# A change to a kernel

A Trainium2 kernel in raw Bass. Each change is traced through the code before it is run; then its result is given, and at the end why.

## The inputs

From the reference program:

~~~python
D_MODEL = 2048
BATCH = 1
SEQ = 256
DEPTH = 2
N_EVEN = (DEPTH + 1) // 2
N_ODD = DEPTH // 2
GLA_HEADS = 4
GLA_DK = 128
GLA_DV = 256
GLA_GATE_RANK = 16
GLA_TAU = 16.0
GLA_CHUNK = 64
DIL_PAIRS = ((128, 1), (512, 4), (2048, 16))
DIL_GROUPS = len(DIL_PAIRS)
DIL_HEADS = 4
DIL_HEAD_DIM = 128
DIL_BLOCK = 128
MLSTM_HEADS = 4
MLSTM_DQK = 128
MLSTM_DV = 256
MLSTM_CONV = 4
MLSTM_CHUNK = 64
MLA_HEADS = 8
MLA_Q_RANK = 512
MLA_KV_RANK = 512
MLA_NOPE = 128
MLA_ROPE = 64
MLA_DV = 128
ROPE_THETA = 10000.0
ATTN_BLOCK = 128
FFN_HIDDEN = -((-8 * D_MODEL) // (3 * 256)) * 256
DEEPNORM_ALPHA = (2.0 * DEPTH) ** 0.25
DEEPNORM_BETA = (8.0 * DEPTH) ** -0.25
GLA_QK_W = GLA_HEADS * GLA_DK
GLA_V_W = GLA_HEADS * GLA_DV
DIL_W = DIL_GROUPS * DIL_HEADS * DIL_HEAD_DIM
EVEN_SPLITS = (GLA_QK_W, GLA_QK_W, GLA_V_W, GLA_GATE_RANK, GLA_V_W, DIL_W, DIL_W, DIL_W)
EVEN_IN = sum(EVEN_SPLITS)
EVEN_OUT = GLA_V_W + DIL_HEADS * DIL_HEAD_DIM
MQK_W = MLSTM_HEADS * MLSTM_DQK
def setup_inputs(seed=0):
    out = dict(first_inputs(seed))
    for name, value in second_inputs(seed + 1).items():
        if name != "x":
            out[name + "_2"] = value
    return out
def setup_inputs(seed=0):
    import zlib
    import numpy as np
    out = dict(_drawn_inputs(seed))
    spreads = {}
    factors = {'even_gla_bg': 6.011,
     'even_gla_norm_g': 8.0,
     'odd_conv_b': 8.0,
     'odd_mlstm_bi': 64.0,
     'odd_mlstm_norm_g': 111.268,
     'odd_mla_qnorm_g': 8.0,
     'odd_mla_kvnorm_g': 8.0,
     'ssm_lam_re_2': 200.0,
     'ssm_lam_im_2': 36.944,
     'ssm_log_dt_2': 42.504,
     'ssm_b_re_2': 51.008,
     'ssm_b_im_2': 51.752,
     'ssm_c_re_2': 50.016,
     'ssm_c_im_2': 51.064,
     'b_glu_2': 2.671,
     'na_rpb_2': 2.883}
    for name, (base, spread) in spreads.items():
        noise = np.random.default_rng([zlib.crc32(name.encode()), seed]).standard_normal(out[name].shape)
        drawn = base * np.exp(spread * noise) if base else spread * noise
        out[name] = __import__('jax').numpy.asarray(drawn.astype(out[name].dtype))
    for name, factor in factors.items():
        out[name] = (out[name] * factor).astype(out[name].dtype)
    return out
~~~

## The kernel

This version passes the check below. Parts that the changes do not touch are left out, as marked.

~~~python
from collections import Counter
from contextlib import ExitStack, contextmanager
import math
import numpy as np
import concourse.bass as bass
from concourse import mybir
F32 = mybir.dt.float32
F32R = mybir.dt.float32r
I32 = mybir.dt.int32
ACT = mybir.ActivationFunctionType
ALU = mybir.AluOpType
AX_X = mybir.AxisListType.X
P = 128
TOK = 256
TT = TOK // P
D = 2048
KT_D = D // P
BLK = 512
# ... lines 19 to 21 left out
CHUNK = 64
# ... lines 23 to 36 left out
class Count:
# ... lines 38 to 40 left out
        self.per = {}
        self.end = 0
        self.base = 0
        self.side = None
# ... lines 45 to 47 left out
    def stage(self, side):
        self.base, self.side = self.n["unit"], side
        self.base_block = self.n["block"] + 4
    def beside(self):
        if self.side is not None:
            self.side(self.n["unit"] - self.base - 1)
    def until(self, unit):
        return self.now("unit", unit - self.n["unit"])
    def freed(self, block):
        v = block // 2 + 1
        return v if self.i is None else v + self.i * (self.per["block"] // 2)
# ... lines 59 to 75 left out
def units_of(kts, cols):
    most = max(1, UNIT // cols)
    n = -(-kts // most)
    size = -(-kts // n)
    return [(k, min(size, kts - k)) for k in range(0, kts, size)]
def build(nc, A, out, upto=99):
    ctx = ExitStack()
    base = -(-nc.sbuf_base // 64) * 64
# ... lines 84 to 93 left out
    SCR = 20480
    aT_hi = at("act_hi", SCR, [P, KT_D, TOK], F32R)
    aT_lo = at("act_lo", SCR + 4096, [P, KT_D, TOK], F32R)
    hT_hi = at("hid_hi", SCR + 8192, [P, 8, TOK], F32R)
    hT_lo = at("hid_lo", SCR + 10240, [P, 8, TOK], F32R)
# ... lines 99 to 104 left out
    def scr(off, shape, dt=F32):
        n_view[0] += 1
        assert off + int(np.prod(shape[1:])) <= 12288
        return at(f"scratch_{n_view[0]}", SCR + off, shape, dt)
# ... lines 109 to 117 left out
    lo_ready = sem("lo_ready")
    w_used = sem("w_used")
    acc_free = [sem("acc_free0"), sem("acc_free1")]
# ... lines 121 to 136 left out
    def unit_load(sp, c, src, cols):
# ... lines 138 to 140 left out
        if u >= RAW_SLOTS:
            sp.wait_ge(lo_ready, c.now("unit", 1 - RAW_SLOTS))
# ... lines 143 to 149 left out
    def unit_hi(act, c, size):
        u = c.n["unit"]
        act.wait_ge(landed[u % RAW_SLOTS], c.now("unit", RAW_SLOTS, RAW_SLOTS, 16))
        if u >= SPLIT_SLOTS:
            act.wait_ge(w_used, c.now("unit", 1 - SPLIT_SLOTS))
        nc.scalar.copy(w_hi[:, u % SPLIT_SLOTS, :size], raw[:, u % RAW_SLOTS, :size]).then_inc(hi_ready, 1)
        c.n["unit"] += 1
    def unit_lo(dve, c, size):
        u = c.n["unit"]
        dve.wait_ge(hi_ready, c.now("unit", 1))
# ... lines 160 to 162 left out
    def block_split(one, eng, c, kts, cols, between=None):
        us = units_of(kts, cols)
        for j, (_, nk) in enumerate(us):
            if between is not None and j == (len(us) + 1) // 2:
                between()
                between = None
            one(eng, c, nk * cols)
            c.beside()
        c.end = c.n["unit"]
        c.n["block"] += 1
        if between is not None:
            between()
    def block_mm(pe, c, kts, cols, hi, lo, k0=0, stands=None):
        b = c.n["block"]
        pair = b % 2
        if b >= 2:
            pe.wait_ge(acc_free[pair], c.freed(b - 2))
        for k, nk in units_of(kts, cols):
            s = c.n["unit"] % SPLIT_SLOTS
            if stands is not None:
                stands(k // 2)
            pe.wait_ge(lo_ready, c.now("unit", 1))
            for j in range(nk):
                wh = w_hi[:, s, j * cols:(j + 1) * cols]
                wl = w_lo[:, s, j * cols:(j + 1) * cols]
                for m in range(TT):
                    ah = hi[:, k0 + k + j, m * P:(m + 1) * P]
                    al = lo[:, k0 + k + j, m * P:(m + 1) * P]
                    o = psum[:, 2 * pair + m, :cols]
                    nc.tensor.matmul(o, ah, wh, start=(k + j == 0), stop=False)
                    nc.tensor.matmul(o, ah, wl, start=False, stop=False)
                    last = nc.tensor.matmul(o, al, wh, start=False, stop=(k + j == kts - 1))
            last.then_inc(w_used, 1)
            c.n["unit"] += 1
            c.beside()
        c.n["block"] += 1
    def evac_at(eng, c, e, block, do):
        eng.wait_ge(w_used, c.base + e + 1)
# ... lines 201 to 203 left out
        last.then_inc(acc_free[pair], 1)
    def narrow_mm(pe, c, cols):
        pair = c.n["block"] % 2
        pe.wait_ge(acc_free[pair], c.freed(c.n["block"] - 2))
        o = psum[:cols, 2 * pair, :TOK]
        for k, nk in units_of(KT_D, cols):
            s = c.n["unit"] % SPLIT_SLOTS
            pe.wait_ge(lo_ready, c.now("unit", 1))
# ... lines 212 to 221 left out
    def evac(eng, c, end, block, dst, do):
        eng.wait_ge(w_used, c.until(end))
# ... lines 224 to 226 left out
        last.then_inc(acc_free[pair], 1)
# ... lines 228 to 238 left out
    def turn_take_hi(act, c, dst):
        act.wait_ge(turned, c.now("turn", 1))
        t = c.n["turn"]
        nc.scalar.copy(dst, psum[:, 4 + t % 2, :]).then_inc(turn_hi, 1)
        c.n["turn"] += 1
        c.n["split_turn"] += 1
    def turn_take_lo(dve, c, dst, hi):
        dve.wait_ge(turn_hi, c.now("split_turn", 1))
        t = c.n["turn"]
        nc.vector.tensor_tensor(dst, psum[:, 4 + t % 2, :], hi.bitcast(F32), ALU.subtract).then_inc(turn_free[t % 2], 1)
        c.n["turn"] += 1
        c.n["split_turn"] += 1
    def gained_hi(act, c, k, gain, hi=aT_hi):
        act.wait_ge(turned, c.now("turn", 1))
        t = c.n["turn"]
        for j in range(2):
            last = nc.scalar.activation(hi[:, k + j, :], psum[:, 4 + t % 2, j * TOK:(j + 1) * TOK], ACT.Copy,
                                        scale=gain[:, j:j + 1])
# ... lines 257 to 259 left out
    def gained_lo(dve, c, k, gain, hi=aT_hi, lo=aT_lo):
        dve.wait_ge(turn_hi, c.now("split_turn", 1))
        t = c.n["turn"]
        for j in range(2):
            last = nc.vector.scalar_tensor_tensor(
                out=lo[:, k + j, :], in0=psum[:, 4 + t % 2, j * TOK:(j + 1) * TOK], scalar=gain[:, j:j + 1],
                in1=hi[:, k + j, :].bitcast(F32), op0=ALU.mult, op1=ALU.subtract)
# ... lines 267 to 281 left out
    def take_act_hi(act, c, hi, kts, k0=0):
        for k in range(0, kts, 2):
            turn_take_hi(act, c, hi[:, k0 + k:k0 + k + 2, :].rearrange("p k t -> p (k t)"))
    def take_act_lo(dve, c, hi, lo, kts, k0=0):
        for k in range(0, kts, 2):
            turn_take_lo(dve, c, lo[:, k0 + k:k0 + k + 2, :].rearrange("p k t -> p (k t)"),
                         hi[:, k0 + k:k0 + k + 2, :].rearrange("p k t -> p (k t)"))
    LEAD = KT_D // 2
    LEAD_EARLY = 2
    def lead_early(one, eng, c):
        for _ in range(LEAD_EARLY):
            one(eng, c, UNIT)
    def lead_split(one, eng, c, take, prepare=None):
        if prepare is not None:
            prepare(0)
            prepare(1)
        for u in range(LEAD):
            if prepare is not None and u in (2, 4):
# ... lines 300 to 304 left out
        c.end = c.n["unit"]
        c.n["block"] += 1
    def lead_hi(act, c, gain=None, also=None):
        def take(k):
            if gain is None:
                turn_take_hi(act, c, aT_hi[:, k, :].rearrange("p k t -> p (k t)"))
            else:
                gained_hi(act, c, k.start, gain[:, k])
            if also is not None:
                also(k.start // 2)
        lead_split(unit_hi, act, c, take)
    def lead_lo(dve, c, prepare, gain=None):
        def take(k):
            if gain is None:
                turn_take_lo(dve, c, aT_lo[:, k, :].rearrange("p k t -> p (k t)"), aT_hi[:, k, :].rearrange("p k t -> p (k t)"))
            else:
                gained_lo(dve, c, k.start, gain[:, k])
        lead_split(unit_lo, dve, c, take, prepare)
    def second_block(c, e):
        first = c.base_block
        if e < 72 - 8:
            return first + (e + 16) // 8
        return first + 10 + (e - 64) // 2
    def second_stage(eng, c, one):
        block_split(one, eng, c, KT_D, BLK)
        block_split(one, eng, c, KT_D, BLK)
        for _ in range(8):
            block_split(one, eng, c, KT_D, BLK)
        for _ in range(17):
            block_split(one, eng, c, 4, BLK)
        c.side = None
    def lead_mm(pe, c, src, stands):
# ... lines 337 to 344 left out
        if b >= 2:
            pe.wait_ge(acc_free[pair], c.freed(b - 2))
        for u in range(LEAD):
# ... lines 348 to 350 left out
            pe.wait_ge(lo_ready, c.now("unit", 1))
            s = c.n["unit"] % SPLIT_SLOTS
            for j in range(2):
                wh, wl = (w[:, s, j * BLK:(j + 1) * BLK] for w in (w_hi, w_lo))
                for m in range(TT):
                    ah, al = (a[:, 2 * u + j, m * P:(m + 1) * P] for a in (aT_hi, aT_lo))
# ... lines 357 to 361 left out
            c.n["unit"] += 1
# ... lines 363 to 385 left out
    ln_vec = [[big(o, [P, D]), big(o + D, [P, D])] for o in (12544, 10784, 10912, 10240)]
# ... lines 387 to 417 left out
    def block_at(c, e):
        return c.base_block + sum(e >= end for end in c.ends)
    def mixer_stage(c, side, ends):
        c.stage(side)
        c.base -= LEAD
        c.base_block = c.n["block"] - 1
        c.ends = ends
    def taken(eng, c, e):
        b = block_at(c, e)
        eng.wait_ge(acc_free[b % 2], c.freed(b))
    def mixer_splits(one, eng, c, blocks):
        for kts, cols in blocks:
            block_split(one, eng, c, kts, cols)
# ... lines 431 to 497 left out
    def latent_item(i):
        h, m = i // 2, i % 2
        q, nk, r = slice(m * P, (m + 1) * P), P * (m + 1), slice(64 * (h % 2), 64 * (h % 2) + 64)
        return {"i": i, "n": 8 + i, "sc": l_sc, "pt": l_pt, "stat": l_stat, "cols": nk,
                "pairs": [(lqT[:, h, q], lkT[:, h, :nk]), (lqrT[r, h // 2, q], lkrT[r, :nk])],
                "add": mla_mask[:, 128:256] if m == 0 else mla_mask[:, :], "scale": 192 ** -0.5,
# ... lines 504 to 515 left out
    vs = [big(13312, [P, TT, BLK]), big(6144, [P, TT, BLK]), mv]
    acc = [big(o, [P, TT, BLK]) for o in (11264, 12288, 13312, 5120)]
    acc_last = big(4096, [P, TT, BLK])
    zeros = big(6144, [P, 256])
    y_ssm = big(14336, [P, TT, BLK])
    t_glu = big(15360, [P, TT, BLK])
    mix_post = big(16384, [P, D])
    b_glu = big(18432, [P, 512])
    mlp_post = big(2048, [P, D])
    dump = scr(0, [P, TT, D])
    GJ = 32
    T4 = 4
    NCH = TOK // T4
    par = big(19456, [P, 22, GJ])
    bst = big(2048, [P, 2, 6144])[:, :, 0:2048].rearrange("p r (n s e) -> p r n s e", s=T4, e=16)
    braw = big(4096, [P, 2, GJ, 16])
    bbar = big(5120, [P, 2, GJ, 16])
    coef = [big(o, [P, 2, GJ, 16]) for o in (4096, 10240)]
    part_a = big(6144, [P, 2, GJ, 16])
# ... lines 535 to 542 left out
    ux = scr(8192, [NCH, GJ, T4, 16])
    hs = scr(8192, [P, NCH, 2, GJ])
# ... lines 545 to 562 left out
    acc_y = big(4096, [P, TT, D])
    SEC_COLS = [3072, 0, 1024, 2048, 512, 1536, 2560, 3584]
    def sec_item(i):
        g, h, m = i // 8, i % 8 // 2, i % 2
        q = slice(m * P, (m + 1) * P)
        return {"i": i, "n": 24 + i, "sc": n_sc, "pt": n_pt, "stat": n_stat, "cols": TOK,
                "pairs": [(qT[g][:, h, q], kT[g][:, h, :])], "add": bias[:, i % 4, :] if g < 2 else zeros[:], "scale": 1.0,
# ... lines 570 to 594 left out
    def item_act(act, c, it):
        i, n, cols = it["i"], it["n"], it["cols"]
        least, total, _ = item_stat(it)
        def exp():
            act.wait_ge(att_scaled, n + 1)
            of = it["sc"][:, i % 2, :cols]
            nc.scalar.activation(of, of, ACT.Exp, bias=least, scale=-1.0, accum_out=total).then_inc(att_exped, 1)
# ... lines 602 to 606 left out
    def item_dve(dve, c, it):
        i, n, cols = it["i"], it["n"], it["cols"]
        least, total, inv = item_stat(it)
        def scale():
# ... lines 611 to 613 left out
            nc.vector.tensor_tensor_reduce(it["sc"][:, i % 2, :cols], psum[:, 6, 0:cols], it["add"], -it["scale"], 3e38,
# ... lines 615 to 618 left out
            nc.vector.tensor_scalar(it["out"], psum[:, 7, 0:P], inv, None, ALU.mult).then_inc(att_done, 1)
        return scale, finish
    def sec_starts(v):
        return {**{31 + i: i for i in range(8)}, **{54 + i: 8 + i for i in range(8)}, **{68 + i: 16 + i for i in range(8)}}.get(v)
    def ffn(which):
        if which < 2:
# ... lines 625 to 631 stand in the diff
    def fused(E, link, out, in0, scalar, in1, op0, op1, tmp):
        if tmp is None:
            return E.scalar_tensor_tensor(out=out, in0=in0, scalar=scalar, in1=in1, op0=op0, op1=op1)
        link(E.tensor_scalar(tmp, in0, scalar, None, op0))
        return E.tensor_tensor(out, tmp, in1, op1)
    def turns_of(E, link, ang_, whole, turn_, tmp=None):
# ... lines 638 to 648 left out
    def ssm_tables(pool, pc):
# ... lines 650 to 680 left out
        first, second = slice(0, 64), slice(64, 128)
        pool.wait_ge(ready("ssm_b"), 16 * 8)
        src = braw
        for k in range(T4):
            dst = coef[k % 2] if k else bbar
            times(dst, src, 0 if k else 2, 1 if k else 4, (ALU.subtract, ALU.add))
            for ri in range(2):
                G.tensor_copy(bst[first, ri, :, T4 - 1 - k, :], dst[first, ri, :, :])
# ... lines 689 to 694 left out
        for k in range(T4):
            dst = coef[k % 2]
            times(dst, src, 0, 1, (ALU.add, ALU.subtract))
            for ri in range(2):
                G.tensor_copy(cout[first, ri, :, k, :], dst[first, ri, :, :])
# ... lines 700 to 703 left out
    block = ctx.enter_context(nc.Block())
    @block.sync
    def _(sp):
        c = Count()
        def hidden(which):
            w1, w2, n, cols, kts = ffn(which)
            def step(ch, first=False):
                for col in cols(ch):
                    block_load(sp, c, w1, 0, KT_D, col, BLK)
                if not first:
                    for j in range(4):
                        block_load(sp, c, w2, (ch - 1) * kts * P, kts, j * BLK, BLK)
            step(0, True)
            step(1)
            at_ch = 2
            for trips in loops_of(which, n):
                if at_ch > 2:
                    step(at_ch)
                    at_ch += 1
# ... lines 723 to 728 stand in the diff
        for k, nk in units_of(KT_D, BLK):
            if k % 4 == 0:
                for m in range(TT):
                    col = slice(k * P, (k + 4) * P)
                    sp.dma_start(x[:, m, col], A["x"][0, m * P:(m + 1) * P, col]).then_inc(ready(f"x_in{k // 4}"), 16)
# ... lines 734 to 738 left out
        for row, kts in ((0, 8), (1024, 4)):
# ... lines 740 to 758 left out
        if upto >= 5:
            block_load(sp, c, A["w_mem_kv_2"][0], 0, KT_D, 0, BLK)
            block_load(sp, c, A["w_mem_kv_2"][0], 0, KT_D, BLK, BLK)
            def beside_loads(u):
# ... lines 763 to 769 left out
                if i is not None:
# ... lines 771 to 773 left out
            c.stage(beside_loads)
# ... lines 775 to 784 left out
            c.stage(None)
# ... lines 786 to 794 left out
    def _(pool):
# ... lines 796 to 802 left out
        for dst, src in ((wg2[:], A["even_gla_wg2"][0]), (gla_bg[:], A["l_gla_bg"]), (restart[:], A["c_restart"]),
                         (chunk_pred[:], A["c_chunk_pred"]), (dil_mask[:], A["c_dil_mask"])):
# ... lines 805 to 807 left out
        def vectors(n, which, layer):
            name = f"vec{n}"
            spread(ln_vec[n][0][:], A[f"{which}_g"][layer:layer + 1, :]).then_inc(ready(name), 16)
            spread(ln_vec[n][1][:], A[f"{which}_b"][layer:layer + 1, :]).then_inc(ready(name), 16)
# ... lines 812 to 890 left out
    def _(act):
# ... lines 892 to 894 left out
        def blocks_only(n, kts):
            for _ in range(n):
                block_split(unit_hi, act, c, kts, BLK)
        def layer_norm(n):
            if upto > n:
                lead_early(unit_hi, act, c)
# ... lines 901 to 904 left out
        def square_quarter(src, q, away=dump):
            for m in range(TT):
                col = slice(q * BLK, (q + 1) * BLK)
                last = A_(away[:, m, col], src[:, m, col], ACT.Square, accum_out=sumsq[:, 4 * m + q:4 * m + q + 1])
            last.then_inc(ready("squared"), 1)
        def row_rms(k):
            act.wait_ge(ready("square_sum"), k)
            root(rms[:, 0:2], rms[:, 2:4], eps6, 1 / D).then_inc(ready("row_rms"), 1)
# ... lines 913 to 940 left out
        def root(dst, src, eps_, scale=1.0):
            return A_(dst, src, ACT.Sqrt, bias=eps_, scale=scale)
        def squares(src, dst, away=None):
# ... lines 944 to 946 left out
            away = psum[:, 6 + k % 2, :] if away is None else away[:, k % 2, :]
# ... lines 948 to 954 left out
        def odd_act(u):
# ... lines 956 to 972 left out
            if e == 17:
                act.wait_ge(w_used, c.base + 18)
                nc.scalar.copy(tail_T[:], psum[:72, 2 * (b % 2), :TOK]).then_inc(acc_free[b % 2], 1)
            if e == 19:
                tail_turn.append(c.n["turn"])
                act_turn(act, c, lqkv[:, :, 1016:1088])
            if e in (18, 20, 22, 23):
# ... lines 980 to 982 left out
                gained_hi(act, c, k, (qn_g if k < 4 else kvn_g)[:, k % 4:k % 4 + 2], hT_hi)
# ... lines 984 to 1046 left out
            if e == 64:
                act.wait_ge(ready("ml_rows"), 1)
                for n in range(4):
                    ch = slice(n * CHUNK, (n + 1) * CHUNK)
# ... lines 1051 to 1086 left out
        def even_act(u):
# ... lines 1088 to 1095 left out
            if e == 16:
                act.wait_ge(w_used, c.base + 17)
                nc.scalar.copy(g1T[:], psum[:16, 2 * (b % 2), :TOK]).then_inc(acc_free[b % 2], 1)
# ... lines 1099 to 1106 left out
            if e == 21:
                act_link(c, A_(ge[:], ge[:], ACT.Exp, scale=-1.0))
            if e == 22:
                A_(ge[:], ge[:], ACT.Ln, bias=one).then_inc(ready("gla_soft"), 1)
            if e == 25:
                act.wait_ge(ready("gla_b"), 1)
                A_(ge[:], gb[:], ACT.Exp, scale=1 / 16).then_inc(ready("gla_e"), 1)
            if e == 26:
                A_(gla_a[:], gb[:], ACT.Exp, scale=-1 / 16).then_inc(ready("gla_e"), 1)
                A_(gdec[:], gb[:].rearrange("p (n l) -> p n l", l=CHUNK)[:, :, CHUNK - 1], ACT.Exp, scale=1 / 16).then_inc(ready("gla_e"), 1)
            if e == 27:
                act.wait_ge(ready("gla_end"), 1)
                A_(gke[:], gke[:], ACT.Exp, scale=1 / 16).then_inc(ready("gla_e"), 1)
# ... lines 1120 to 1136 left out
            if 62 <= e < 66:
                if e == 62:
                    act.wait_ge(ready("even_small"), 16 * 6)
                gained_hi(act, c, 2 * (e - 62), gla_g, hT_hi)
# ... lines 1141 to 1149 left out
            if 0 <= i < 8 and e % 2 == 0:
                least, total, _ = (d_stat[:, k, i:i + 1] for k in range(3))
                act.wait_ge(att_scaled, i + 1)
                of = d_sc[:, i % 2, 0:384 * (i % 2 + 1)]
                A_(of, of, ACT.Exp, bias=least, scale=-1.0, accum_out=total).then_inc(att_exped, 1)
            if wide_turn(e) is not None:
                i, (t0, _) = wide_turn(e)
                act_turn(act, c, wide_pt(i, t0, 3))
            if e in (128, 133):
                k = 2 * (128, 133).index(e)
                turn_take_hi(act, c, aT_hi[:, k:k + 2, :].rearrange("p k t -> p (k t)"))
        def second_act(u):
            e = u - 4
            t = c.n["turn"]
            b0 = 0 if e < -16 else second_block(c, e)
# ... lines 1165 to 1177 left out
            if e == -16:
# ... lines 1179 to 1181 left out
                root(mem_rs, mem_rs, eps6, 1 / D).then_inc(ready("mem_root"), 1)
# ... lines 1183 to 1189 left out
            if e == -9:
                act.wait_ge(ready("mem_scale"), 1)
                evac_at(act, c, e, b0, lambda m, o: A_(tok_rows[:, m, :], o, ACT.Copy, scale=mem_rs[:, m:m + 1]))
# ... lines 1193 to 1196 left out
            if e == -1:
                evac_at(act, c, e, b0, lambda m, o: A_(mv[:, m, :], o, ACT.Copy, scale=mem_rs[:, m:m + 1]))
            if e == -3:
                act.wait_ge(ready("x_sum"), 1)
                root(x_rs, x_rs, eps6, 1 / D).then_inc(ready("x_root"), 1)
            if e == 7:
                act.wait_ge(ready("x_scale"), 1)
                evac_at(act, c, e, b0, lambda m, o: A_(tok_rows[:, m, :], o, ACT.Copy, scale=x_rs[:, m:m + 1]))
# ... lines 1205 to 1213 left out
            if e in (15, 23, 39, 47, 63):
                scale = x_rs if e in (23, 47) else x_rsq
                if e == 15:
                    act.wait_ge(ready("ssm_ux"), 16 * TT * T4)
                evac_at(act, c, e, b0, lambda m, o: A_(tok_rows[:, m, :], o, ACT.Copy, scale=scale[:, m:m + 1]))
            if e in (31, 55):
                evac_at(act, c, e, b0, lambda m, o: A_(vs[e // 55][:, m, :], o, ACT.Copy, scale=x_rs[:, m:m + 1]))
# ... lines 1221 to 1233 left out
            if i is not None:
                item_act(act, c, sec_item(i))[0]()
            i = sec_starts(e - 2)
            if i is not None:
# ... lines 1238 to 1269 left out
            if e in (65, 67, 69, 71):
                evac_at(act, c, e, b0, lambda m, o: nc.scalar.copy(acc[(e - 65) // 2][:, m, :], o))
# ... lines 1272 to 1274 left out
            if e in (75, 76):
                k = 12 + 2 * (e - 75)
                turn_take_hi(act, c, aT_hi[:, k:k + 2, :].rearrange("p k t -> p (k t)"))
# ... lines 1278 to 1290 left out
            if e in (92, 94, 96, 98):
# ... lines 1292 to 1296 left out
                if q == 3:
                    act.wait_ge(ready("post_sum"), 1)
                    root(post_sum, post_sum, eps6, 1 / D).then_inc(ready("post_root"), 1)
# ... lines 1300 to 1306 left out
        def hidden(which):
            w1, w2, n, cols, kts = ffn(which)
            r, h = ft_r[which // 2], ft_h[which // 2]
            def take_block(end, b, col, before):
                if which < 2:
                    if before is not None:
                        act.wait_ge(acc_free[before % 2], c.freed(before))
                    evac(act, c, end, b, lambda m: r[:, m, :], lambda m, o, s: A_(o, s, ACT.Silu))
                else:
                    if c.n["hidden_h"]:
                        act.wait_ge(ready("hidden_h"), c.now("hidden_h"))
                    evac(act, c, end, b, lambda m: r[:, m, :], lambda m, o, s: A_(o, s, ACT.Relu, scale=mlp_rs[:, m:m + 1]))
                    act.wait_ge(acc_free[b % 2], c.freed(b))
# ... lines 1320 to 1323 left out
            def step(ch, last_second=None, also=None):
                def beside(u):
                    if also is not None:
                        also(u)
                    if 6 <= u < 6 + kts // 2:
                        k = 2 * (u - 6)
                        turn_take_hi(act, c, hT_hi[:, k:k + 2, :].rearrange("p k t -> p (k t)"))
                start = c.n["block"]
                if last_second is None:
                    start -= 1
                else:
                    c.stage(beside)
                    block_split(unit_hi, act, c, KT_D, BLK)
                end0 = c.end
                def mid():
                    take_block(end0, start, 0, last_second)
                block_split(unit_hi, act, c, KT_D, BLK, mid)
                end1 = c.end
                second = (lambda: take_block(end1, start + 1, BLK, None)) if which == 2 else None
                if last_second is None:
                    if second:
                        second()
                else:
                    for j in range(4):
                        block_split(unit_hi, act, c, kts, BLK, second if j == 0 else None)
                    c.stage(None)
            step(0)
            step(1, c.n["block"] - 1, ssm_first if which == 1 else None)
            for n_loop, trips in enumerate(loops_of(which, n)):
                if n_loop:
# ... lines 1354 to 1376 stand in the diff
        mixer_splits(unit_hi, act, c, EVEN_BLOCKS)
        blocks_only(4, 4)
        c.stage(None)
        layer_norm(1)
        if upto >= 2:
            hidden(0)
            layer_norm(2)
        if upto >= 3:
            mixer_stage(c, odd_act, ODD_ENDS)
            mixer_splits(unit_hi, act, c, ODD_BLOCKS)
            blocks_only(4, 8)
            c.stage(None)
# ... lines 1389 to 1391 left out
        if upto >= 5:
            second_stage(act, c, unit_hi)
        if upto >= 6:
            for u in (98, 99):
                unit_hi(act, c, UNIT)
# ... lines 1397 to 1401 left out
            root(mlp_rs, mlp_rs, eps6, 1 / D).then_inc(ready("mlp_root"), 1)
# ... lines 1403 to 1406 left out
    def _(dve):
# ... lines 1408 to 1412 left out
        def add_out(end, b, dst, j, scale=None):
            def do(m, o, s):
                if scale is None:
                    return TENS(o, o, s, ALU.add)
                return STT(out=o, in0=o, scalar=scale, in1=s, op0=ALU.mult, op1=ALU.add)
            return lambda: evac(dve, c, end, b, lambda m: dst[:, m, j * BLK:(j + 1) * BLK], do)
        def with_stats(add, b, j):
            def go():
                add()
                dve.wait_ge(acc_free[b % 2], c.freed(b))
                for m in range(TT):
                    last = V.bn_stats(stats[:, m, :, :].rearrange("p c s -> p (c s)")[:, 6 * j:6 * j + 6],
# ... lines 1425 to 1439 stand in the diff
                last = V.bn_aggr(mean_var[:, m, :], stats[:, m, :, :].rearrange("p c s -> p (c s)"))
            last.then_inc(ready("ln_stats"), 1)
            dve.wait_ge(ready("ln_stats"), n)
        def ln_quarter(n, q):
            g, b = ln_vec[n - 1]
            if q == 0:
# ... lines 1446 to 1472 left out
        def add_normed(k, g, g_ready):
            row_rms(k)
            dve.wait_ge(ready(g_ready), 16)
            for q in range(4):
                col = slice(q * BLK, (q + 1) * BLK)
                for m in range(TT):
                    last = STT(out=acc_y[:, m, col], in0=acc_y[:, m, col], scalar=rms[:, m:m + 1], in1=g[:, col],
                               op0=ALU.mult, op1=ALU.mult)
# ... lines 1481 to 1487 stand in the diff
            c.n["done"] += 1
        def even_dve(u):
            e = u - 4
            b = block_at(c, e)
            if e in (9, 10, 17, 18, 31, 32, 58, 59, 66, 67, 74, 75, 82, 83, 90, 91, 98, 99):
# ... lines 1493 to 1546 left out
            if 62 <= e < 66:
                gained_lo(dve, c, 2 * (e - 62), gla_g, hT_hi, hT_lo)
            if wide_turn(e) is not None:
# ... lines 1550 to 1566 left out
            if e in (128, 133):
                k = 2 * (128, 133).index(e)
                turn_take_lo(dve, c, aT_lo[:, k:k + 2, :].rearrange("p k t -> p (k t)"),
                             aT_hi[:, k:k + 2, :].rearrange("p k t -> p (k t)"))
# ... lines 1571 to 1593 left out
        def odd_dve(u):
# ... lines 1595 to 1610 left out
            if e in (18, 20, 22, 23):
                k = {18: 0, 20: 2, 22: 4, 23: 6}[e]
                gained_lo(dve, c, k, (qn_g if k < 4 else kvn_g)[:, k % 4:k % 4 + 2], hT_hi, hT_lo)
# ... lines 1614 to 1662 left out
            if e in (58, 61, 65, 70):
                k = 2 * (58, 61, 65, 70).index(e)
                turn_take_lo(dve, c, hT_lo[:, k:k + 2, :].rearrange("p k t -> p (k t)"),
                             hT_hi[:, k:k + 2, :].rearrange("p k t -> p (k t)"))
# ... lines 1667 to 1702 left out
            if e in (60, 61):
                for n in (2 * e - 120, 2 * e - 119):
                    ch = slice(n * CHUNK, (n + 1) * CHUNK)
                    last = (n + 1) * CHUNK - 1
                    link(V.tensor_tensor_scan(rows[:, R_M, ch], zrow[:], rows[:, R_A, ch], m_prev[:, n:n + 1], ALU.add, ALU.max))
# ... lines 1708 to 1778 left out
        def second_dve(u):
            e = u - 4
            b0 = 0 if e < -16 else second_block(c, e)
            if -20 <= e < -12:
                gained_lo(dve, c, 2 * (e + 20), g_mem[:, 2 * (e + 20):2 * (e + 20) + 2])
# ... lines 1784 to 1790 stand in the diff
            if e in (-15, -13, -11, -9):
                ln_quarter(4, (e + 15) // 2)
            if e == -14:
                dve.wait_ge(ready("mem_root"), 1)
                V.reciprocal(mem_rs, mem_rs).then_inc(ready("mem_scale"), 1)
# ... lines 1796 to 1829 left out
            if i is not None:
# ... lines 1831 to 1833 left out
            if i is not None:
# ... lines 1835 to 1838 left out
            if i is not None:
# ... lines 1840 to 1853 left out
            if e in (73, 75, 77, 79):
                to = acc[(e - 73) // 2]
                evac_at(dve, c, e, b0, lambda m, o: TENS(to[:, m, :], to[:, m, :], o, ALU.add))
            if e in (75, 76):
                k = 12 + 2 * (e - 75)
                turn_take_lo(dve, c, aT_lo[:, k:k + 2, :].rearrange("p k t -> p (k t)"),
                             aT_hi[:, k:k + 2, :].rearrange("p k t -> p (k t)"))
            if e == 81:
                dve.wait_ge(ready("b_glu_in"), 16)
                evac_at(dve, c, e, b0, lambda m, o: TENS(t_glu[:, m, :], o, b_glu[:], ALU.add))
# ... lines 1864 to 1874 left out
            if e in (83, 85, 87, 89, 91, 93, 95, 97):
                q = (e - 83) // 2 % 4
                to, ratio = acc[q], (mq_ratio if e < 91 else ys_ratio)
                evac_at(dve, c, e, b0, lambda m, o: STT(out=to[:, m, :], in0=o, scalar=ratio[:, m:m + 1], in1=to[:, m, :],
# ... lines 1879 to 1923 left out
        def hidden(which):
            w1, w2, n, cols, kts = ffn(which)
            r, h = ft_r[which // 2], ft_h[which // 2]
            dst = x if which < 2 else acc_y
            tail = slice(3 * BLK, 4 * BLK)
            if which < 2:
# ... lines 1930 to 1932 left out
            else:
                last = V.memset(acc_y[:, :, tail], 0.0)
            link(last)
            def take_second(end, b):
                dve.wait_ge(acc_free[(b - 1) % 2], c.freed(b - 1))
                evac(dve, c, end, b, lambda m: h[:, m, :], lambda m, o, s: TENS(o, r[:, m, :], s, ALU.mult))
            def first_out(end, b, j):
                if which < 2:
# ... lines 1941 to 1948 stand in the diff
                        k = 2 * (u - 6)
                        turn_take_lo(dve, c, hT_lo[:, k:k + 2, :].rearrange("p k t -> p (k t)"),
                                     hT_hi[:, k:k + 2, :].rearrange("p k t -> p (k t)"))
                start = c.n["block"]
                if ch is None:
                    start -= 1
                else:
                    c.stage(beside)
                    block_split(unit_lo, dve, c, KT_D, BLK, before)
                block_split(unit_lo, dve, c, KT_D, BLK)
                end1 = c.end
                if ch is None:
                    return lambda: take_second(end1, start + 1)
                out_ = (lambda: take_second(end1, start + 1)) if which < 2 else None
                for j in range(4):
                    block_split(unit_lo, dve, c, kts, BLK, out_)
                    e, b = c.end, c.n["block"] - 1
                    out_ = first_out(e, b, j) if first_outs and j < 3 else add_out(e, b, dst, j)
                c.stage(None)
                return out_
            after = step(None, None, False)
            after = step(1, after if which < 2 else None, True)
            if which == 1:
                ssm_ratio()
            for n_loop, trips in enumerate(loops_of(which, n)):
                if n_loop:
                    step(2, add_out(c.end, c.n["block"] - 1, dst, 3), False, True)
# ... lines 1976 to 2000 stand in the diff
        mixer_splits(unit_lo, dve, c, EVEN_BLOCKS)
        residual(4, 1, None)
        c.stage(None)
        layer_norm(1)
        if upto >= 2:
            hidden(0)
            layer_norm(2)
        if upto >= 3:
            mixer_stage(c, odd_dve, ODD_ENDS)
            mixer_splits(unit_lo, dve, c, ODD_BLOCKS)
            residual(8, 3, None)
            c.stage(None)
# ... lines 2013 to 2015 left out
        if upto >= 5:
            second_stage(dve, c, unit_lo)
        if upto >= 6:
            for u in (98, 99):
                unit_lo(dve, c, UNIT)
# ... lines 2021 to 2031 left out
    def _(pe):
# ... lines 2033 to 2043 left out
        def block_taken(e):
            b = second_block(c, e)
            pe.wait_ge(acc_free[b % 2], c.freed(b))
        def tiles(src, k):
            turn(pe, c, [src[:, m, (k + j) * P:(k + j + 1) * P] for j in range(2) for m in range(TT)])
        def even_pe(v):
# ... lines 2050 to 2100 left out
            if 62 <= v < 66:
                h = v - 62
                pe.wait_ge(ready("gla_done"), h + 1)
                latent_turns.append(c.n["turn"])
                tiles(g_o, 2 * h)
            if wide_turn(v) is not None:
# ... lines 2107 to 2142 left out
        def odd_pe(v):
# ... lines 2144 to 2170 left out
            if v in (58, 61, 65, 70):
                h = 2 * (58, 61, 65, 70).index(v)
                pe.wait_ge(att_done, 8 + 2 * h + 4)
                latent_turns.append(c.n["turn"])
# ... lines 2175 to 2247 left out
        def second_pe(v):
            if -20 <= v < -12:
# ... lines 2250 to 2252 left out
                lead_turns.append(c.n["turn"])
# ... lines 2254 to 2259 left out
            if -8 <= v < 0:
                k = 2 * (v + 8)
                pe.wait_ge(ready("x_quarter"), 12 + k // 4 + 1)
                lead_turns.append(c.n["turn"])
# ... lines 2264 to 2288 left out
            if i is not None:
# ... lines 2290 to 2293 left out
            if i is not None:
                item_pe(pe, c, sec_item(i))[1]()
            i = sec_starts(v - 3)
            if i is not None:
# ... lines 2298 to 2343 left out
        def hidden(which):
            w1, w2, n, cols, kts = ffn(which)
            h = ft_h[which // 2]
            def hidden_stands(second, times):
                if which < 2:
                    pe.wait_ge(acc_free[second % 2], c.freed(second))
                else:
                    pe.wait_ge(ready("hidden_h"), times)
            def turn_hidden(k):
                turn(pe, c, [h[:, m, (k + j) * P:(k + j + 1) * P] for j in range(2) for m in range(TT)])
            def step(second, times, also=None):
                def beside(u):
                    if also is not None:
                        also(u)
                    if 2 <= u < 2 + kts // 2:
                        if u == 2:
                            hidden_stands(second, times)
                        turn_hidden(2 * (u - 2))
                if second is not None:
                    c.stage(beside)
                    block_mm(pe, c, KT_D, BLK, aT_hi, aT_lo)
                block_mm(pe, c, KT_D, BLK, aT_hi, aT_lo)
                if second is not None:
                    pe.wait_ge(turn_free[0], c.now("turn", 1, 2))
                    pe.wait_ge(turn_free[1], c.now("turn", 0, 2))
                    for _ in range(4):
                        block_mm(pe, c, kts, BLK, hT_hi, hT_lo)
                    c.stage(None)
            step(None, 0)
            step(c.n["block"] - 1, 2)
            for n_loop, trips in enumerate(loops_of(which, n)):
                if n_loop:
# ... lines 2376 to 2390 stand in the diff
        lead_mm(pe, c, of_x, lambda q: pe.wait_ge(ready(f"x_in{q}"), 16 * TT))
        mixer_stage(c, even_pe, EVEN_ENDS)
        block_mm(pe, c, KT_D, BLK, aT_hi, aT_lo)
        narrow_mm(pe, c, 16)
        for _ in range(13):
            block_mm(pe, c, KT_D, BLK, aT_hi, aT_lo)
# ... lines 2397 to 2399 left out
        for _ in range(4):
            block_mm(pe, c, 8, BLK, hT_hi, hT_lo)
        all_turned()
        c.stage(None)
        for _ in range(4):
            block_mm(pe, c, 4, BLK, aT_hi, aT_lo)
# ... lines 2406 to 2408 left out
        if upto >= 3:
            lead_mm(pe, c, of_x, lambda q: pe.wait_ge(ready("x_quarter"), 4 + q + 1))
            mixer_stage(c, odd_pe, ODD_ENDS)
            block_mm(pe, c, KT_D, BLK, aT_hi, aT_lo)
            narrow_mm(pe, c, 72)
            block_mm(pe, c, KT_D, BLK, aT_hi, aT_lo)
            all_turned()
            for k0, n in ((0, 3), (4, 4)):
                for _ in range(n):
                    block_mm(pe, c, 4, BLK, hT_hi, hT_lo, k0)
            for _ in range(5):
                block_mm(pe, c, KT_D, BLK, aT_hi, aT_lo)
            for t in latent_turns:
                turn_stands(pe, t)
            for _ in range(4):
                block_mm(pe, c, 8, BLK, hT_hi, hT_lo)
            all_turned()
            c.stage(None)
            for _ in range(4):
                block_mm(pe, c, 8, BLK, aT_hi, aT_lo)
# ... lines 2429 to 2431 left out
        if upto >= 5:
            block_mm(pe, c, KT_D, BLK, aT_hi, aT_lo, 0, batch_stands)
            block_mm(pe, c, KT_D, BLK, aT_hi, aT_lo)
            block_mm(pe, c, KT_D, BLK, aT_hi, aT_lo, 0, lambda u: batch_stands(8 + u))
            for _ in range(7):
                block_mm(pe, c, KT_D, BLK, aT_hi, aT_lo)
            for k0, n in ((0, 4), (4, 4), (12, 1), (8, 4), (0, 4)):
                all_turned()
                for _ in range(n):
                    block_mm(pe, c, 4, BLK, aT_hi, aT_lo, k0)
            c.stage(None)
# ... lines 2443 to 2446 left out
def program(nc, shapes, dtypes, upto=99):
    aps = {n[3:]: nc.dram_tensor(n, shapes[n], dtypes[n], kind="ExternalInput").ap() for n in shapes}
    out = nc.dram_tensor("out_x", (1, TOK, D), F32, kind="ExternalOutput").ap()
    build(nc, aps, out, upto)
def tables():
# ... lines 2452 to 2458 left out
    for m in range(TT):
        q = np.arange(P)[:, None] + m * P
        k = np.arange(P * (m + 1))[None, :]
        for window, dilation in ((128, 1), (512, 4), (2048, 16)):
            ok = (k <= q) & ((q - k) % dilation == 0) & (q - k <= window)
            parts.append(np.where(ok, 0.0, NEG).astype(f))
# ... lines 2465 to 2521 left out
~~~

## The check

Each version is built for the chip and then run in the instruction-level simulator with its race detector on. The run must end, and the outputs must be finite and agree with the reference within bounds. A version can fail by a data race, a semaphore race, a deadlock, NaN or inf, wrong values, a read of memory that it has not written, or a refusal by the build. The simulator fills memory that was never written with NaN and refuses most reads of bytes that still belong to an earlier tile. The race detector takes semaphore waits and drains, with what follows from them, as order. Queue order serves between TensorE's matmuls and transposes, except in the row-tile case below; on another engine it does not order a compute instruction's write after an earlier compute instruction's read, whatever the distance. It also counts as data races, when nothing orders them, two engines on one PSUM bank and 32-partition quadrant, reads included; two matmuls from different row tiles of one tiling mode into one bank and quadrant; and two Pool instructions in which different Q7 cores both read or both write the same 16 partitions, the cores being counted from each operand's start partition. A wait on an engine's compute instruction covers its earlier compute instructions. Most reads of SBUF or PSUM bytes last written under another tensor's name are refused, padding included.

## Change 1, to the kernel above

~~~diff
--- before.py
+++ after.py
@@ -625,7 +625,12 @@
             return A["ffn_wgu"][which], A["ffn_wd"][which], HID // 512, lambda ch: (ch * 512, ch * 512 + HID), 4
         return A["w_ff1_2"][0], A["w_ff2_2"][0], FF // 1024, lambda ch: (ch * 1024, ch * 1024 + 512), 8
     def loops_of(which, n):
-        return (5, n - 8) if which == 1 else (n - 2,)
+        return (5, n - 9) if which == 1 else (n - 3,)
+    def last_turn(u, kts, first):
+        k = 2 * (u - first)
+        return k if 0 <= k < kts else None
+    def last_hidden(which):
+        return (hT_hi[:, 4:8, :], hT_lo[:, 4:8, :]) if which < 2 else (aT_hi, aT_lo)
     def ffn_body(kts):
         n = 16 + 4 * len(units_of(kts, 512))
         return {"unit": n, "block": 6, "turn": kts // 2, "split_turn": kts // 2, "hidden_h": 2 if kts == 8 else 0}
@@ -723,6 +728,7 @@
                 with c.loop(sp, trips, {"unit": ffn_body(kts)["unit"]}) as i:
                     step(i + at_ch)
                 at_ch += trips
+            step(n - 1)
             for j in range(4):
                 block_load(sp, c, w2, (n - 1) * kts * P, kts, j * BLK, BLK)
         w = A["even_w_in"][0]
@@ -1354,23 +1360,30 @@
                     step(7, c.n["block"] - 5, ssm_turns)
                 with c.loop(act, trips, ffn_body(kts)) as i:
                     step(i, c.n["block"] - 5)
-            take_act_hi(act, c, hT_hi, kts)
+            def last_turns(u):
+                k = last_turn(u, kts, 20 + kts // 2)
+                if k is not None:
+                    turn_take_hi(act, c, last_hidden(which)[0][:, k:k + 2, :].rearrange("p k t -> p (k t)"))
+            step(n - 1, c.n["block"] - 5, last_turns)
             if which < 2:
                 if which == 1:
                     c.stage(second_act)
                     c.base += 24
                 blocks_only(4, kts)
                 return
-            between = None
-            for j in range(4):
-                block_split(unit_hi, act, c, kts, BLK, between)
-                between = squares_of_out(c.n["block"] - 1, j)
-            between()
+            first = c.n["block"]
+            def beside(u):
+                if u in (8, 12):
+                    j = u // 4 - 2
+                    squares_of_out(first + j, j)
+            c.stage(beside)
+            blocks_only(4, kts)
+            c.stage(None)
+            for j in (2, 3):
+                squares_of_out(first + j, j)
         def squares_of_out(b, j):
-            def go():
-                act.wait_ge(acc_free[b % 2], c.freed(b))
-                square_quarter(acc_y, j)
-            return go
+            act.wait_ge(acc_free[b % 2], c.freed(b))
+            square_quarter(acc_y, j)
         lead_early(unit_hi, act, c)
         lead_hi(act, c)
         mixer_stage(c, even_act, EVEN_ENDS)
@@ -1425,15 +1438,27 @@
                                       x[:, m, j * BLK:(j + 1) * BLK])
                 last.then_inc(ready("ln_cols"), 1)
             return go
+        def outs_beside(kts, out_of, before=None):
+            side, u0, b0 = c.side, c.n["unit"], c.n["block"]
+            per = len(units_of(kts, BLK))
+            outs = [(-1, before)] if before is not None else []
+            outs += [(per * (j + 1) - 1, out_of(u0 + per * (j + 1), b0 + j, j)) for j in range(4)]
+            def also(u):
+                e = u + c.base - u0 - 4
+                while outs and outs[0][0] <= e:
+                    outs.pop(0)[1]()
+                if side is not None:
+                    side(u)
+            c.side = also
+            return outs
         def residual(kts, n, scale=ALPHA):
-            out_ = None
+            outs = outs_beside(kts, lambda end, b, j: with_stats(add_out(end, b, x, j, scale), b, j))
             for j in range(4):
-                block_split(unit_lo, dve, c, kts, BLK, out_)
-                b = c.n["block"] - 1
-                out_ = with_stats(add_out(c.end, b, x, j, scale), b, j)
+                block_split(unit_lo, dve, c, kts, BLK)
             if upto > n:
                 lead_early(unit_lo, dve, c)
-            out_()
+            for _, out_ in outs:
+                out_()
         def ln_aggregate(n):
             dve.wait_ge(ready("ln_cols"), 4 * n)
             for m in range(TT):
@@ -1481,7 +1506,6 @@
                 link(last)
                 TENS(x[:, :, col], x[:, :, col], acc_y[:, :, col], ALU.add).then_inc(ready("x_quarter"), 1)
         pr = lambda k: par[:, k, :]
-        held = []
         def done(name):
             k = 88 + c.n["done"] % 8
             V.tensor_copy(smalls[:, k:k + 1], ident[:, 0:1]).then_inc(ready(name), 1)
@@ -1784,7 +1808,6 @@
                 if e == -13:
                     done("mem_turned")
             if e == -17:
-                held[0]()
                 ln_aggregate(4)
                 dve.wait_ge(ready("mem_squared"), 1)
                 V.reduce_sum(mem_rs, mem_sq.rearrange("p (m q) -> p m q", q=4), AX_X).then_inc(ready("mem_sum"), 1)
@@ -1941,8 +1964,10 @@
                     return add_out(end, b, x, j, ALPHA)
                 return lambda: evac(dve, c, end, b, lambda m: dst[:, m, j * BLK:(j + 1) * BLK],
                                     lambda m, o, s: V.tensor_copy(o, s))
-            def step(ch, before, first_outs, passed=False):
+            def step(ch, before, first_outs, passed=False, also=None):
                 def beside(u):
+                    if also is not None:
+                        also(u)
                     if passed and 4 <= u < 20:
                         c.n["turn"] += 1
                     if 6 <= u < 6 + kts // 2:
@@ -1976,25 +2001,29 @@
                 end, b = c.end, c.n["block"] - 1
                 with c.loop(dve, trips, ffn_body(kts) | {"dve_step": 0}):
                     step(2, add_out(end, b, dst, 3), False)
-            end, b = c.end, c.n["block"] - 1
-            add_out(end, b, dst, 3)()
-            take_act_lo(dve, c, hT_hi, hT_lo, kts)
-            out_ = None
+            def last_turns(u):
+                k = last_turn(u, kts, 20 + kts // 2)
+                if k is not None:
+                    hi, lo = last_hidden(which)
+                    turn_take_lo(dve, c, lo[:, k:k + 2, :].rearrange("p k t -> p (k t)"),
+                                 hi[:, k:k + 2, :].rearrange("p k t -> p (k t)"))
+            before = step(2, add_out(c.end, c.n["block"] - 1, dst, 3), False, False, last_turns)
             if which == 1:
                 c.stage(second_dve)
                 c.base += 24
+            def out_of(end, b, j):
+                out_ = add_out(end, b, dst, j)
+                return with_stats(out_, b, j) if which < 2 else out_
+            outs = outs_beside(kts, out_of, before)
             for j in range(4):
-                block_split(unit_lo, dve, c, kts, BLK, out_)
-                b = c.n["block"] - 1
-                out_ = add_out(c.end, b, dst, j)
-                if which < 2:
-                    out_ = with_stats(out_, b, j)
+                block_split(unit_lo, dve, c, kts, BLK)
             if which == 1:
-                held.append(out_)
                 return
+            c.side = None
             if which < 2 and upto > 2 * which + 2:
                 lead_early(unit_lo, dve, c)
-            out_()
+            for _, out_ in outs:
+                out_()
         lead_early(unit_lo, dve, c)
         lead_lo(dve, c, None)
         mixer_stage(c, even_dve, EVEN_ENDS)
@@ -2376,15 +2405,20 @@
                     step(c.n["block"] - 5, 0, ssm_turns)
                 with c.loop(pe, trips, ffn_body(kts)) as i:
                     step(c.n["block"] - 5, 4 + 2 * i)
-            hidden_stands(c.n["block"] - 5, 2 * n)
-            for k in range(0, kts, 2):
-                turn_hidden(k)
+            up = c.n["block"] + 1
+            def last_turns(u):
+                k = last_turn(u, kts, 16 + kts // 2)
+                if k is not None:
+                    if k == 0:
+                        hidden_stands(up, 2 * n)
+                    turn_hidden(k)
+            step(c.n["block"] - 5, 2 * n - 2, last_turns)
             wait_turns(pe, c)
             if which == 1:
                 c.stage(second_pe)
                 c.base += 24
             for _ in range(4):
-                block_mm(pe, c, kts, BLK, hT_hi, hT_lo)
+                block_mm(pe, c, kts, BLK, *last_hidden(which))
         def of_x(m, k):
             return x[:, m, k * P:(k + 1) * P]
         pe.wait_ge(ready("ident"), 16)
~~~

### Trace

1. The diff in order.
 - `loops_of`: one trip fewer. New `last_turn`, and `last_hidden`, which gives `hT[:, 4:8]` for the FFNs and `aT_hi, aT_lo` for the MLP (`which == 2`).
 - Sync: adds `step(n - 1)`.
 - ACT: the last step is peeled with `last_turns`; the first two MLP squares move into `beside` at units 8 and 12 of the closing four blocks, and the other two come after them.
 - DVE: new `outs_beside` used by `residual` and `hidden`; `held` removed, from second_dve too; `step` gains `also`.
 - PE: peeled step, turns taken inside it, and the closing `block_mm` reads `*last_hidden(which)`.

2. Trip counts. HID = 5632, so n = 11. For `which == 0` there are 8 trips covering chunks 2..9, then 10. For `which == 1`, 5 trips cover 2..6, then `step(7)`, then 2 trips for 8 and 9, then 10. Sync loads w1 of chunk 10 and w2 of chunk 9, and the final loop loads w2 of chunk 10. The counts agree on the printed engines. Pool's lines are left out and are not guessed at.

3. Unit size. `LEAD = KT_D // 2` with two 512-column k-tiles per unit gives 1024 elements per unit. A KT_D block is thus 8 units; kts = 4 gives 2 and kts = 8 gives 4. A step is 24 units for the FFN and 32 for the MLP.

4. Could the last turns precede the hidden values? For kts = 4 PE turns at u = 18, 19; ACT and DVE take at 22, 23. PE first runs `hidden_stands(up, 2 * n)`, with `up` the step's second block. DVE's `take_second` sits between units 16 and 17, and its inputs are blocks PE finished by unit 15. PE unit 18 needs nothing later from DVE than its lo of unit 18. For kts = 8 the turns are at 20..23 and the takes at 24..27, with `hidden_h >= 2n`; the previous step waits 2n - 2. The order holds.

5. Does the last step's take overwrite operands still in use? For the FFN, `hT[:, 4:8]` is disjoint from `hT[:, 0:4]`, which the step's w2 blocks read. For the MLP, aT is read by units 0..15, and ACT's write into aT waits on `turned`, set by transposes PE issues after unit 20. The Trainium skill's TensorE page states that matmuls complete in program order, so those aT reads are finished. This closes.

6. Does `outs_beside` deadlock? `also` computes e = idx - 4, idx counting from u0. For kts = 4: `before` at idx 3, outs at idx 5, 7, 9, 11. PE block b0+1 (units 2, 3) needs `before`; DVE's lo of unit 3 needs only a split slot used by an earlier unit, in block b0 at most with two or more slots. Block b0+2 (units 4, 5) needs out 0, issued after lo 5; block b0+3 needs out 1, after lo 7. After the four blocks, `lead_early` covers two units and the leftover outs run. No cycle appears.

7. `which == 1`. The wrapped side persists into second_stage. Out 2 fires at idx 9 and out 3 at idx 11, where the second stage has u = -13 and e = -17. `also` pops out 3 before calling `second_dve`, so `ln_aggregate(4)` still follows the fourth `ln_cols`, in place of `held[0]()`. PE unit 8 needs out 2, which needs only PE unit 5. This closes.

8. The MLP end. kts = 8, per = 4, closing units idx 0..15. DVE's outs fire at idx 7, 11, 15 and after the loop. ACT's `if u in (8, 12)` calls `squares_of_out(first + 0, 0)` and `(first + 1, 1)`. Each waits `acc_free[b % 2]` for its own block. ACT at idx 8 waits for DVE's idx 7 work, which needs hi 7, already issued. No deadlock.

9. Where do those squares write? `square_quarter(src, q, away=dump)` writes `away[:, m, col]`, and `dump = scr(0, [P, TT, D])` lies at SCR + 0, 2·2048 = 4096 elements. `aT_hi = at("act_hi", SCR, [P, KT_D, TOK], F32R)` is also at SCR, 16·256 = 4096 elements. The two coincide exactly. Quarter 0 with m = 0 covers elements 0..511, which are aT_hi k-tiles 0 and 1.

10. Who reads those k-tiles then? PE now runs `block_mm(pe, c, kts, BLK, *last_hidden(which))`, with aT_hi k-tiles 0..7 as stationary operand. Each of the four blocks rereads k-tiles 0, 1 at its first unit: idx 0, 4, 8, 12. Before the change these blocks read hT at SCR + 8192, so the dump over aT did no harm.

11. Is the square ordered against PE's idx 8 reads? ACT issues hi 8, then waits for out 0's `acc_free`, then squares. PE's idx 8 waits for the same `acc_free` and for `lo_ready` of unit 8, which DVE raises after hi 8, issued before the square. Neither waits on the other: ACT waits on no `w_used` covering idx 8, and PE waits on nothing after the square. An ACT write and a PE read of the same SBUF bytes stand unordered.

12. What about idx 12? Its weights come from hi 12, issued on ACT after the idx 8 square, so PE then reads squares of acc_y in place of hidden values, under another tensor's name. The idx 12 square (quarter 1, elements 512..1023, k-tiles 2, 3) meets PE's idx 13 reads, whose hi 13 follows it. So wrong data and a foreign-name read also follow.

13. Weighing. Loop counts, turns and acc_free handovers hold. The fault is the squares' dump lying over `act_hi`, which now holds the last MLP hidden operand while three matmul blocks can still be running. The first meeting, ACT's square at unit 8 against PE's unit 8 matmuls, is unordered on every schedule, so a data race is the expected first report. The foreign-name read and wrong values are close behind.

Verdict before the run: it fails with a data race (chance of passing: 4 in 100).

### Result

The version failed with a data race.

~~~text
RaceCondition: Single-core race (core 0)
READ(act_hi_53) without proper synchronization with prior op WRITE(scratch_114_172) which is Activation instruction #1902, but this READ is only synchronized with Activation instructions through #1901.
Prior Instruction I-6864 : ACT Activation wait:S[acc_free1]>=126 out=[dt.float32@scratch_114_172_set:[[4096, 128], [1, 512]], dt.float32@smalls_58_set+16:[[128, 128], [1, 1]]] in=[dt.float32@big_138_196_set:[[4096, 128], [1, 512]], 0, 1, 0] func=ActivationFunctionType.Square 
Current Instruction I-22354 :  PE Matmult wait:S[lo_ready]>=1148 out=[dt.float32@psum_set+1024:[[4096, 128], [1, 512]]] in=[dt.float32r@weights_hi_50_set+3072:[[4096, 128], [1, 512]], dt.float32r@act_hi_53_set:[[4096, 128], [1, 128]]] start_tensor_calc=True stop_tensor_calc=False tile_size=(128, 128) tile_position=(0, 0) 
~~~

## Trying a fix

Steps 9 to 11 found it: `WRITE(scratch_114_172)`, ACT #1902, is the `Square` into `dump`; `READ(act_hi_53)` is PE's matmul waiting for `lo_ready`>=1148, synchronized only through #1901. The closing squares need a dump outside `aT_hi` and `aT_lo`; the hidden tiles' bytes are idle then.

~~~diff
--- before.py
+++ after.py
@@ -524,4 +524,5 @@
     mlp_post = big(2048, [P, D])
     dump = scr(0, [P, TT, D])
+    late_dump = scr(8192, [P, TT, D])
     GJ = 32
     T4 = 4
@@ -1384,5 +1385,5 @@
         def squares_of_out(b, j):
             act.wait_ge(acc_free[b % 2], c.freed(b))
-            square_quarter(acc_y, j)
+            square_quarter(acc_y, j, late_dump)
         lead_early(unit_hi, act, c)
         lead_hi(act, c)
~~~

The new dump spans scratch 8192 to 12288, exactly `hT_hi` and `hT_lo`, within the assertion. Their last PE readers precede the closing blocks, and `acc_free` from DVE follows its `w_used` wait and its own `hT_hi` reads, so each square is ordered after them. No printed line reads those bytes later. The remaining risk is a left-out use after the MLP or a second fault behind the first; both look small. Chance of passing: 88 in 100.

The patched version passed the check.

The run confirms that, with the closing squares dumped over the hidden tiles' bytes, the whole kernel passes the simulator's check; the patched version was not run on a chip. The patch cures the fault: the write and the operand no longer share bytes. It adds no wait and keeps both the peeled step and the earlier squares. The left-out use feared in the forecast raised nothing in the run.

## Why change 1 failed

The deciding rule is the check's own: the race detector takes waits and drains, with what follows from them, as order, and between the square and the later matmul there are none. Before the change the closing blocks read `hT_hi, hT_lo` at SCR + 8192 and SCR + 10240, which the dump did not touch. A chip would be harmed: the Trainium skill's architecture overview calls unsynced concurrent access to the same memory a real hazard, and k-tiles 0 and 1 are read again in the fourth block, after hi 12, which ACT issues behind the square.

The trace in hindsight. Steps 9 to 11 decided it. Step 13's "three matmul blocks can still be running" is one too many: when the wait of the square at unit 8, for the evacuation of the first block, passes, the block from unit 12 cannot have begun, the block from unit 8 waits for the same evacuation and is not ordered against the square, and the one at units 4 to 7 is still running only if PE lags. The reported pair fits the block `first + 2` at unit 8: the square's output and input start at offset 0 of their tensors, so it is quarter 0, which waits for block `first`; its wait on `acc_free1` makes `first` odd, and psum+1024 is bank 2, which is pair 1. Step 4's "the previous step waits 2n - 2" is false: the peeled step itself waits 2n - 2 at its unit 2, for the previous step's values, and the previous step, the last loop trip, waits `4 + 2 * i` = 2n - 4; the order it concludes still holds. Step 6 rests on two or more split slots, a count that stands on a left-out line; the message's `weights_hi_50_set+3072` is slot 3 of 1024 elements each, so there are at least four. The pass of the patched version settles that the turns and `outs_beside` hold in the simulator.

To carry over. When a change moves an operand into another buffer, or moves a scratch-writing instruction earlier, list every view at that address, throwaway outputs like `dump` included, and check that each such write is ordered after the operand's last reader, or before the operand itself is written. A wait that orders the scratch write between the operand's write and one of its reads removes the race there but leaves wrong data, as in the fourth block here.
